# A change to a kernel

A Trainium2 kernel in Tile for eight cores. Each change is traced through the code before it is run; then its result is given, and at the end why.

## The inputs

From the reference program:

~~~python
D_MODEL = 1024
BATCH = 1
SEQ = 1024
DEPTH = 1
CHUNK = 64
N_PREV_CHUNKS = 8
BAND_CHUNKS = N_PREV_CHUNKS + 1
N_HEADS = 16
HEAD_DIM = 64
D_ATTN = N_HEADS * HEAD_DIM
D_CONV = D_MODEL
CONV_WIDTH = 3
MAX_REL = 256
D_FF = 4 * D_MODEL
N_BRANCHES = 2
EPS = 1e-6
NEG_INF = -1e30
kernel_name = "chunk_causal_hybrid_attn_shortconv_block"
_drawn_inputs = setup_float32
def setup_float32(seed: int = 0) -> dict:
    key = jax.random.key(0)
    ks = jax.random.split(key, 20)
    f32 = jnp.float32
    d_in = 3 * D_ATTN + 3 * D_CONV
    return {
        "x": jax.random.normal(ks[0], (BATCH, SEQ, D_MODEL), f32),
        "norm1_g": 1.0 + 0.05 * jax.random.normal(ks[1], (D_MODEL,), f32),
        "w_in": jax.random.normal(ks[2], (D_MODEL, d_in), f32) * D_MODEL ** -0.5,
        "q_norm_g": 1.0 + 0.05 * jax.random.normal(ks[3], (HEAD_DIM,), f32),
        "k_norm_g": 1.0 + 0.05 * jax.random.normal(ks[4], (HEAD_DIM,), f32),
        "rel_bias": 0.5 * jax.random.normal(ks[5], (N_HEADS, 2 * MAX_REL + 1), f32),
        "conv_w": jax.random.normal(ks[6], (CONV_WIDTH, D_CONV), f32) * CONV_WIDTH ** -0.5,
        "conv_b": 0.02 * jax.random.normal(ks[7], (D_CONV,), f32),
        "w_attn_proj": jax.random.normal(ks[8], (D_ATTN, D_MODEL), f32) * D_ATTN ** -0.5,
        "w_conv_proj": jax.random.normal(ks[9], (D_CONV, D_MODEL), f32) * D_CONV ** -0.5,
        "w_gate": jax.random.normal(ks[10], (D_MODEL, N_BRANCHES * D_MODEL), f32) * D_MODEL ** -0.5,
        "b_gate": 0.02 * jax.random.normal(ks[11], (N_BRANCHES * D_MODEL,), f32),
        "w_out": jax.random.normal(ks[12], (D_MODEL, D_MODEL), f32) * D_MODEL ** -0.5,
        "norm2_g": 1.0 + 0.05 * jax.random.normal(ks[13], (D_MODEL,), f32),
        "w_up": jax.random.normal(ks[14], (D_MODEL, D_FF), f32) * D_MODEL ** -0.5,
        "w_down": jax.random.normal(ks[15], (D_FF, D_MODEL), f32) * D_FF ** -0.5,
    }
def setup_float32(seed=0):
    import zlib
    import numpy as np
    out = dict(_drawn_inputs(seed))
    spreads = {}
    factors = {'q_norm_g': 8.0, 'k_norm_g': 8.0, 'conv_b': 5.523, 'b_gate': 8.0}
    for name, (base, spread) in spreads.items():
        noise = np.random.default_rng([zlib.crc32(name.encode()), seed]).standard_normal(out[name].shape)
        drawn = base * np.exp(spread * noise) if base else spread * noise
        out[name] = __import__('jax').numpy.asarray(drawn.astype(out[name].dtype))
    for name, factor in factors.items():
        out[name] = (out[name] * factor).astype(out[name].dtype)
    return out
def setup_inputs():
    return {k: jnp.asarray(v).astype(jnp.bfloat16) for k, v in setup_float32(0).items()}
~~~

## The kernel

This version passes the check below.

~~~python
import concourse.bass as bass
from concourse import mybir
from concourse.masks import make_identity
from concourse.kernels.custom_comms.mesh import (
    tile_mesh_allgather_device,
    tile_mesh_alltoall_device,
)
AF = mybir.ActivationFunctionType
ALU = mybir.AluOpType
BF = mybir.dt.bfloat16
F32 = mybir.dt.float32
GROUPS = [list(range(8))]
EPS = 1e-6
NEG = -1e30
def input_shard_spec():
    every = ("core_a", "core_b", "hbm")
    return {
        "rel_bias": (every, None),
        "conv_w": (None, every),
        "conv_b": (every,),
        "w_gate": (None, every),
        "b_gate": (every,),
    }
def kernel(tc, ins, outs):
    nc = tc.nc
    x, w_in = ins["x"][0], ins["w_in"]
    out = outs[0][0]
    with (
        tc.sbuf_pool(name="const", bufs=1) as cp,
        tc.sbuf_pool(name="work", bufs=2) as wp,
        tc.sbuf_pool(name="weights", bufs=14) as wc,
        tc.psum_pool(name="ps", bufs=2) as ps,
    ):
        def dep(inst, prev, kind, reason):
            tc.add_manual_dep(inst.ins, prev.ins.name,
                              mybir.DependencyInfo(kind, mybir.DependencyReason.DATA), reason=reason)
        bulk = []
        def load(dst, src, behind=None):
            d = nc.sync.dma_start(out=dst, in_=src)
            if behind:
                dep(d, behind, mybir.DependencyClass.Sync, "leave the queue to the exchange")
            depth = 6 if len(bulk) < 18 else 3
            if len(bulk) >= depth:
                dep(d, bulk[-depth], mybir.DependencyClass.Sync, "load pacing")
            bulk.append(d)
        def slot(name):
            return wc.tile([128, 4096], BF, name=name, tag="wch")
        pid = nc.sync.partition_id()
        ppid = nc.gpsimd.partition_id()
        xts = []
        xall = wp.tile([128, 8192], BF, name="xall", tag="xall", bufs=1)
        win_t = [slot("wqkv"), slot("wconv")]
        win = [t[:, 0:3072].rearrange("p (k j c) -> p k j c", k=8, j=3) for t in win_t]
        def load_x(i):
            t = xall[:, i * 1024:(i + 1) * 1024]
            load(t, x[i * 128:(i + 1) * 128, :])
            xts.append(t)
        def load_win(j, a, b):
            load(win[j // 3][:, a:b, j % 3, :],
                 w_in[a * 128:b * 128, bass.ds(pid * 128 + j * 1024, 128)].rearrange("(k p) c -> p k c", p=128))
        load_x(0)
        load_x(1)
        load_win(0, 0, 4)
        load_win(1, 0, 4)
        load_x(2)
        load_win(0, 4, 8)
        load_win(1, 4, 8)
        load_x(3)
        load_win(2, 0, 8)
        for i in range(4, 8):
            load_x(i)
        for j in (4, 5, 3):
            load_win(j, 0, 8)
        wg = [t[:, 3072:4096].rearrange("p (k c) -> p k c", k=4) for t in win_t]
        for a in range(2):
            load(wg[a], ins["w_gate"][a * 512:(a + 1) * 512, :].rearrange("(k p) c -> p k c", p=128))
        x_own = cp.tile([128, 1024], BF, name="x_own")
        def chunk(src, behind=None):
            t = slot("wch")
            p, a, b = src.shape
            v = t[:].rearrange("p (a b) -> p a b", a=a)
            load(v[:, 0:a // 2], src[:, 0:a // 2], behind)
            load(v[:, a // 2:a], src[:, a // 2:a])
            return v
        wz = cp.tile([128, 128], BF, name="wz")
        nc.vector.memset(wz[:], 0.0)
        warm = cp.tile([128, 1], F32, name="warm")
        nc.scalar.activation(warm[:], wz[:, 0:1], AF.Exp)
        prm = cp.tile([22, 128], BF, name="prm")
        nc.scalar.dma_start(out=prm[0:8, :], in_=ins["norm1_g"][:].rearrange("(k p) -> k p", p=128))
        wacc = ps.tile([128, 512], F32, name="wacc", tag="acc")
        for _ in range(36):
            nc.tensor.matmul(wacc[:, 0:128], lhsT=wz[:], rhs=wz[:], start=True, stop=True)
        half = cp.tile([128, 4], F32, name="half")
        nc.vector.memset(half[:], -0.5)
        qn = [cp.tile([128, 3, 128], BF, name=f"qn{b}") for b in range(2)]
        sqs = [cp.tile([128, 4, 65], F32, name=f"sqs{b}") for b in range(2)]
        for b in range(2):
            nc.vector.memset(qn[b][:, 0:2, :], 0.0)
            nc.vector.memset(sqs[b][:, :, 64:65], EPS)
        U = cp.tile([128, 1026], BF, name="U")
        nc.vector.memset(U[:, 0:2], 0.0)
        rbs = cp.tile([2, 512], BF, name="rbs")
        nc.gpsimd.dma_start(out=rbs[:, 0:384], in_=ins["rel_bias"][:, 129:513])
        ident = cp.tile([128, 128], BF, name="ident")
        make_identity(nc, ident[:])
        qkb = cp.tile([128, 2, 64], BF, name="qkb")
        nc.gpsimd.dma_start(out=qkb[:, 0, :], in_=ins["q_norm_g"][:].unsqueeze(0).to_broadcast([128, 64]))
        nc.gpsimd.dma_start(out=qkb[:, 1, :], in_=ins["k_norm_g"][:].unsqueeze(0).to_broadcast([128, 64]))
        nc.vector.tensor_copy(out=rbs[:, 384:512], in_=rbs[:, 383:384].to_broadcast([2, 128]))
        brev = wp.tile([128, 640], F32, name="brev", tag="t", bufs=3)[:].bitcast(BF)
        brev = brev[:, 0:768].rearrange("p (h j) -> p h j", h=2)
        def load_brev():
            for h in range(2):
                r = rbs[h:h + 1, :]
                nc.gpsimd.dma_start(out=brev[:, h, :],
                                    in_=bass.AP(r.tensor, r.offset, [list(r.ap[0]), [1, 128], [1, 384]]))
        prmT = cp.tile([128, 22], F32, name="prmT")
        g1, g2, bgt, cw, cb = prmT[:, 0:8], prmT[:, 8:16], prmT[:, 16:18], prmT[:, 18:21], prmT[:, 21:22]
        hbg = cp.tile([128, 2], F32, name="hbg")
        prm_src = [(8, 16, ins["norm2_g"][:].rearrange("(k p) -> k p", p=128)),
                   (16, 18, ins["b_gate"][:].rearrange("(k p) -> k p", p=128)),
                   (18, 21, ins["conv_w"][:, :]), (21, 22, ins["conv_b"][:].unsqueeze(0))]
        def load_prm():
            a, b, src = prm_src.pop(0)
            nc.gpsimd.dma_start(out=prm[a:b, :], in_=src)
        def prm_T(a, b):
            ptp = ps.tile([128, 1024], BF, name="ptp", tag="att")
            nc.tensor.transpose(ptp[:, 0:b], prm[0:b, :], ident[0:b, 0:b])
            nc.vector.tensor_copy(out=prmT[:, a:b], in_=ptp[:, a:b])
            if b > 16:
                nc.vector.tensor_scalar(out=hbg[:], in0=bgt, scalar1=0.5, scalar2=None, op0=ALU.mult)
        snd_c = cp.tile([128, 8, 128], BF, name="snd_c")
        snd_a = cp.tile([128, 8, 128], BF, name="snd_a")
        hT = wp.tile([128, 8, 1024], BF, name="hT", tag="hT", bufs=1)
        dgs, pss = {}, {}
        def norm1(i):
            ss = wp.tile([128, 2], F32, name="ss", tag="ss", bufs=5)
            nc.scalar.activation(snd_a[:].rearrange("p a b -> p (a b)"), xts[i], AF.Square, scale=1.0 / 32, accum_out=ss[:, 0:1])
            nc.gpsimd.tensor_scalar(out=ss[:, 1:2], in0=ss[:, 0:1], scalar1=EPS, scalar2=None, op0=ALU.add)
            nc.gpsimd.tensor_tensor(out=ss[:, 1:2], in0=ss[:, 1:2], in1=half[:, 0:1], op=ALU.pow)
            dgs[i] = ss
        def diag(i):
            dg = wp.tile([128, 128], BF, name="dg", tag="dg", bufs=2)
            nc.vector.tensor_scalar(out=dg[:], in0=ident[:], scalar1=dgs[i][:, 1:2], scalar2=None, op0=ALU.mult)
            dgs[i] = dg
        def make_hT_mm(i):
            tp = ps.tile([128, 8, 128], F32, name="htp", tag="sc")
            for k in range(8):
                nc.tensor.matmul(tp[:, k, :], lhsT=xts[i][:, k * 128:(k + 1) * 128], rhs=dgs[i][:], start=True, stop=True)
            pss["h", i] = tp
        def make_hT_out(i):
            tp = pss["h", i]
            nc.vector.tensor_tensor(out=hT[:, :, i * 128:(i + 1) * 128], in0=tp[:],
                                    in1=g1.unsqueeze(2).to_broadcast([128, 8, 128]), op=ALU.mult)
        QKT = cp.tile([128, 3, 1024], BF, name="QKT")
        V = cp.tile([128, 8, 128], BF, name="V")
        gqk = cp.tile([128, 64], F32, name="gqk")
        VA = 3
        def qkv_mm(i):
            acc = ps.tile([128, 512], F32, name="qkv", tag="acc")
            n = 256 if i < VA else 384
            for k in range(8):
                nc.tensor.matmul(acc[:, 0:n], lhsT=hT[:, k, i * 128:(i + 1) * 128],
                                 rhs=win[0][:, k].rearrange("p j c -> p (j c)")[:, 0:n], start=(k == 0), stop=(k == 7))
            pss[i] = acc
        def v_first():
            acc = ps.tile([128, 1024], BF, name="vacc", tag="att")[:].bitcast(F32)
            for i in range(VA):
                for k in range(8):
                    nc.tensor.matmul(acc[:, i * 128:(i + 1) * 128], lhsT=hT[:, k, i * 128:(i + 1) * 128],
                                     rhs=win[0][:, k, 2, :], start=(k == 0), stop=(k == 7))
            nc.scalar.copy(V[:, 0:VA, :], acc[:, 0:VA * 128].rearrange("p (a b) -> p a b", a=VA))
        rqs = {}
        def qkv_sq(i):
            acc, sq = pss[i], sqs[i % 2]
            nc.scalar.activation(sq[:, :, 0:64], acc[:, 0:256].rearrange("p (a b) -> p a b", a=4), AF.Square, scale=0.125)
            if i >= VA:
                nc.scalar.copy(V[:, i, :], acc[:, 256:384])
            rq = wp.tile([128, 4], F32, name="rq", tag="rq", bufs=3)
            rqs[i] = rq
        def qkv_sum(i):
            rq, sq = rqs[i], sqs[i % 2]
            nc.vector.tensor_reduce(out=rq[:], in_=sq[:], axis=mybir.AxisListType.X, op=ALU.add)
            nc.gpsimd.tensor_tensor(out=rq[:], in0=rq[:], in1=half[:], op=ALU.pow)
        def qk_norm(i):
            acc, q, rq = pss[i], qn[i % 2], rqs[i]
            for h in range(2):
                nc.vector.scalar_tensor_tensor(out=q[:, h, h * 64:(h + 1) * 64], in0=acc[:, h * 64:(h + 1) * 64],
                                               scalar=rq[:, h:h + 1], in1=gqk[:], op0=ALU.mult, op1=ALU.mult)
            nc.vector.tensor_tensor(out=q[:, 2, :].rearrange("p (h d) -> p h d", h=2),
                                    in0=acc[:, 128:256].rearrange("p (h d) -> p h d", h=2),
                                    in1=rq[:, 2:4].unsqueeze(2).to_broadcast([128, 2, 64]), op=ALU.mult)
        def qk_T(i):
            tp = ps.tile([128, 1024], BF, name="qkt", tag="att")
            for j in range(3):
                nc.tensor.transpose(tp[:, j * 128:(j + 1) * 128], qn[i % 2][:, j, :], ident[:])
            nc.scalar.copy(QKT[:, :, i * 128:(i + 1) * 128], tp[:, 0:384].rearrange("p (j t) -> p j t", j=3))
        bias = cp.tile([128, 2, 640], BF, name="bias")
        def make_bias():
            nc.gpsimd.tensor_copy(out=bias[:, :, 256:640], in_=brev[:, :, ::-1])
            nc.gpsimd.tensor_copy(out=bias[:, :, 0:256], in_=brev[:, :, 383:384].to_broadcast([128, 2, 256]))
            nc.gpsimd.memset(bias[0:64, :, 576:640], NEG)
            nc.gpsimd.memset(bias[64:128, :, 0:64], NEG)
        rcv_c = cp.tile([128, 8, 128], BF, name="rcv_c")
        rcv_a = cp.tile([128, 8, 128], BF, name="rcv_a")
        snd_g = cp.tile([128, 8, 256], BF, name="snd_g")
        rcv_g = cp.tile([128, 16, 128], BF, name="rcv_g")
        cst = {}
        def proj_T(w, j, th, early, mid=None):
            if early:
                acc = ps.tile([128, 1024], F32, name="cacc", tag="sc")[:, 0:512]
            else:
                acc = ps.tile([128, 512], F32, name="cacc", tag="acc")[:]
            for k in range(8):
                nc.tensor.matmul(acc, lhsT=w[k // 4][:, k % 4, j * 128:(j + 1) * 128], rhs=hT[:, k, th * 512:(th + 1) * 512],
                                 start=(k == 0), stop=(k == 7))
                if k == 3:
                    yield
                    if mid:
                        mid()
                    yield
            yield
            cst["acc"] = acc
        wcn = [win_t[1][:, a * 1536:(a + 1) * 1536].rearrange("p (k c) -> p k c", k=4) for a in range(2)]
        def conv_cg(th, early=False):
            yield from proj_T(wcn, 1, th, early)
            cgs = wp.tile([128, 512], F32, name="cgs", tag="f512", bufs=3)
            nc.scalar.copy(cgs[:], cst["acc"])
            cst["cg"] = cgs
        def conv_xc(th, early=False):
            yield from proj_T(wcn, 2, th, early)
            o = th * 512
            nc.vector.tensor_tensor(out=U[:, 2 + o:2 + o + 512], in0=cst["acc"], in1=cst["cg"][:], op=ALU.mult)
            t1 = wp.tile([128, 512], F32, name="t1", tag="f512", bufs=3)
            nc.gpsimd.tensor_scalar(out=t1[:], in0=U[:, o + 2:o + 514], scalar1=cw[:, 2:3], scalar2=cb,
                                    op0=ALU.mult, op1=ALU.add)
            cst["t1"] = t1
        def conv_bg(th, early=False):
            o = th * 512
            def taps():
                t1 = cst["t1"]
                nc.vector.scalar_tensor_tensor(out=t1[:], in0=U[:, o + 1:o + 513], scalar=cw[:, 1:2], in1=t1[:],
                                               op0=ALU.mult, op1=ALU.add)
                nc.vector.scalar_tensor_tensor(out=t1[:], in0=U[:, o:o + 512], scalar=cw[:, 0:1], in1=t1[:],
                                               op0=ALU.mult, op1=ALU.add)
            yield from proj_T(wcn, 0, th, early, taps)
            nc.vector.tensor_tensor(out=snd_c[:, th * 4:th * 4 + 4, :].rearrange("p a b -> p (a b)"),
                                    in0=cst["acc"], in1=cst["t1"][:], op=ALU.mult)
            if th == 1:
                tile_mesh_alltoall_device(tc, rcv_c[:], snd_c[:], "R p S f -> S p R f", replica_groups=GROUPS, stream="c")
        def gate(j, th):
            yield from proj_T(wg, j, th, False)
            tg = wp.tile([128, 512], F32, name="tg", tag="f512", bufs=3)
            nc.scalar.activation(tg[:], cst["acc"], AF.Tanh, bias=hbg[:, j:j + 1], scale=0.5)
            nc.gpsimd.tensor_scalar(out=snd_g[:, th * 4:th * 4 + 4, j * 128:(j + 1) * 128],
                                    in0=tg[:].rearrange("p (a b) -> p a b", a=4), scalar1=0.5, scalar2=0.5,
                                    op0=ALU.mult, op1=ALU.add)
            if j == 1 and th == 1:
                tile_mesh_alltoall_device(tc, rcv_g[:].rearrange("p (r j) f -> p r (j f)", r=8), snd_g[:],
                                          "R p S f -> S p R f", replica_groups=GROUPS, stream="g")
        def drain(g):
            for _ in g:
                pass
        def step(g):
            if g is not None:
                next(g, None)
        def span(qb):
            nk = min(qb + 1, 5)
            return nk, nk * 128
        def score_mm(qb):
            nk, W = span(qb)
            k0 = (qb + 1 - nk) * 128
            scs = []
            for h in range(2):
                sc = ps.tile([128, 1024], F32, name="sc", tag="sc")
                for a in range(0, W, 512):
                    n = min(512, W - a)
                    nc.tensor.matmul(sc[:, a:a + n], lhsT=QKT[:, h, qb * 128:(qb + 1) * 128],
                                     rhs=QKT[:, 2, k0 + a:k0 + a + n], start=True, stop=True)
                scs.append(sc)
            return dict(qb=qb, sc=scs, t=[], nm=[], P=[], rs=wp.tile([128, 2], F32, name="rsum", tag="rsum", bufs=3))
        def score_max(st, h):
            nk, W = span(st["qb"])
            t = wp.tile([128, 640], F32, name="t", tag="t", bufs=3)
            nm = wp.tile([128, 1], F32, name="nm", tag="nm", bufs=4)
            nc.vector.tensor_tensor_reduce(out=t[:, 0:W], in0=st["sc"][h][:, 0:W], in1=bias[:, h, 640 - W:640],
                                           scale=-1.0, scalar=3e38, op0=ALU.add, op1=ALU.min, accum_out=nm[:])
            st["t"].append(t)
            st["nm"].append(nm)
        def score_exp(st, h):
            nk, W = span(st["qb"])
            P = wp.tile([128, 640], BF, name="P", tag="P", bufs=4)
            nc.scalar.activation(P[:, 0:W], st["t"][h][:, 0:W], AF.Exp, bias=st["nm"][h][:], scale=-1.0,
                                 accum_out=st["rs"][:, h:h + 1])
            st["P"].append(P)
        def out_T(st):
            qb = st["qb"]
            tp = ps.tile([128, 512], F32, name="ot", tag="acc")[:].bitcast(BF)
            nc.tensor.transpose(tp[:, 0:128], st["ob"][:].rearrange("p h d -> p (h d)"), ident[:])
            nc.scalar.copy(snd_a[:, qb, :], tp[:, 0:128])
        def attend(pst, st, nst, fill, whole):
            qb = st["qb"]
            nk, W = span(qb)
            if nst:
                score_max(nst, 0)
            if pst:
                out_T(pst)
            at, PTs = [], []
            for h in range(2):
                at.append(ps.tile([128, 1024], BF, name="att", tag="att"))
                for j in range(nk):
                    nc.tensor.transpose(at[h][:, j * 128:(j + 1) * 128], st["P"][h][:, j * 128:(j + 1) * 128], ident[:])
                PTs.append(wp.tile([128, 640], BF, name="PT", tag="PT"))
            nc.vector.tensor_copy(out=PTs[0][:, 0:W], in_=at[0][:, 0:W])
            nc.scalar.copy(PTs[1][:, 0:W], at[1][:, 0:W])
            if nst:
                score_max(nst, 1)
                score_exp(nst, 0)
                score_exp(nst, 1)
            step(fill)
            if whole:
                step(fill)
                step(fill)
            o = at[0][:, 768:1024].bitcast(F32)
            for h in range(2):
                for j in range(nk):
                    nc.tensor.matmul(o[:, h * 64:(h + 1) * 64], lhsT=PTs[h][:, j * 128:(j + 1) * 128],
                                     rhs=V[:, qb + 1 - nk + j, h * 64:(h + 1) * 64],
                                     start=(j == 0), stop=(j == nk - 1))
            rr = wp.tile([128, 2], F32, name="rr", tag="rr")
            nc.vector.reciprocal(rr[:], st["rs"][:])
            st["ob"] = ob = wp.tile([128, 2, 64], BF, name="ob", tag="ob")
            nc.vector.tensor_tensor(out=ob[:], in0=o.rearrange("p (h d) -> p h d", h=2),
                                    in1=rr[:].unsqueeze(2).to_broadcast([128, 2, 64]), op=ALU.mult)
            step(fill)
        wcv = []
        first_mm = []
        def proj_own(w, rcv, a, tag):
            acc = ps.tile([128, 512 if tag == "acc" else 1024], F32, name="pacc", tag=tag)
            acc = acc[:, 0:512].rearrange("p (a b) -> p a b", a=4)
            for j in range(4):
                for k in range(8):
                    mm = nc.tensor.matmul(acc[:, j, :], lhsT=w[k // 4][:, k % 4, (a * 4 + j) * 128:(a * 4 + j + 1) * 128],
                                     rhs=rcv[:, k, :], start=(k == 0), stop=(k == 7))
                    if rcv is rcv_a and not first_mm:
                        first_mm.append(mm)
                yield
            cst["acc"] = acc
        bg1, g00, g10 = conv_bg(1), gate(0, 0), gate(1, 0)
        fills = [conv_cg(1), conv_xc(1), bg1, bg1, g00, g00, g10, g10]
        early = [conv_cg(0, True), conv_xc(0, True), conv_bg(0, True)]
        with tc.manual_schedule():
            norm1(0)
            norm1(1)
            load_brev()
            diag(0)
            prm_T(0, 8)
            st = pst = None
            for s in range(11):
                if s < 8:
                    make_hT_mm(s)
                if 3 <= s:
                    qk_T(s - 3)
                if s + 2 < 8:
                    norm1(s + 2)
                if s in (1, 2, 3):
                    make_hT_out(s)
                if s + 1 < 8:
                    diag(s + 1)
                if s < 8 and s not in (1, 2, 3):
                    make_hT_out(s)
                if s == 1:
                    nc.vector.scalar_tensor_tensor(out=gqk[:], in0=qkb[:, 0, :], scalar=0.125, in1=qkb[:, 1, :],
                                                   op0=ALU.mult, op1=ALU.mult)
                if 2 <= s < 10:
                    qk_norm(s - 2)
                if 1 <= s < 9:
                    qkv_mm(s - 1)
                    if s == VA:
                        v_first()
                    qkv_sq(s - 1)
                    qkv_sum(s - 1)
                if 4 <= s < 10:
                    step(early[(s - 4) // 2])
                    step(early[(s - 4) // 2])
                if 1 <= s < 5:
                    load_prm()
                if s == 5:
                    make_bias()
                if s == 6:
                    prm_T(8, 22)
                if s == 8:
                    st = score_mm(0)
                    for h in range(2):
                        score_max(st, h)
                        score_exp(st, h)
                if s >= 9:
                    nst = score_mm(s - 8)
                    attend(pst, st, nst, fills[s - 9], True)
                    pst, st = st, nst
            nc.gpsimd.tensor_copy(out=x_own[:], in_=xall[:, bass.ds(ppid * 1024, 1024)])
        def rows(w, n):
            r = 1024 // n
            return [chunk(ins[w][k * r:(k + 1) * r, :].rearrange("(k p) c -> p k c", p=128)) for k in range(n)]
        wcv.extend(rows("w_conv_proj", 2))
        wat = rows("w_attn_proj", 2)
        wou = rows("w_out", 2)
        late = wp.tile([128, 8192], BF, name="late", tag="xall", bufs=1)
        def part(a, n):
            return late[:, a * 128:(a + n) * 128].rearrange("p (a b) -> p a b", a=n)
        uT, mc, mT, x2T = part(0, 32), part(32, 8), part(40, 8), part(48, 8)
        x2 = late[:, 7168:8192]
        ENG = mybir.EngineType
        with tc.manual_schedule(engines={ENG.PE, ENG.Activation, ENG.DVE}):
            for qb in range(2, 8):
                nst = score_mm(qb + 1) if qb < 7 else None
                attend(pst, st, nst, fills[qb], False)
                pst, st = st, nst
            out_T(pst)
        tile_mesh_alltoall_device(tc, rcv_a[:], snd_a[:], "R p S f -> S p R f", replica_groups=GROUPS, stream="a")
        with tc.manual_schedule(engines={ENG.PE}):
            for g in (gate(0, 1), gate(1, 1)):
                drain(g)
            ycs = []
            for a in range(2):
                drain(proj_own(wcv, rcv_c, a, "acc"))
                ycs.append(cst["acc"])
            ya = None
            for a in range(2):
                drain(proj_own(wat, rcv_a, a, "sc"))
                s = slice(a * 4, a * 4 + 4)
                nc.vector.tensor_tensor(out=mc[:, s, :], in0=ycs[a], in1=rcv_g[:, 8 + a * 4:12 + a * 4, :], op=ALU.mult)
                m1 = wp.tile([128, 4, 128], BF, name="m1", tag="m1")
                nc.vector.tensor_tensor(out=m1[:], in0=cst["acc"], in1=rcv_g[:, s, :], op=ALU.mult)
                nc.vector.tensor_tensor(out=mT[:, s, :], in0=m1[:], in1=mc[:, s, :], op=ALU.add)
        wu = [chunk(ins["w_up"][:, c * 512:(c + 1) * 512].rearrange("(k p) f -> p k f", p=128)) for c in range(8)]
        ss2 = cp.tile([128, 4], F32, name="ss2")
        xo = ps.tile([128, 2, 512], F32, name="xo", tag="sc")
        def out_mm(n, ks):
            for k in ks:
                nc.tensor.matmul(xo[:, n, :], lhsT=mT[:, k, :], rhs=wou[k // 4][:, k % 4, n * 512:(n + 1) * 512],
                                 start=(k == 0), stop=(k == 7))
        def up_mm(acc, c, ks):
            for f in range(4):
                for k in ks:
                    nc.tensor.matmul(acc[:, f * 128:(f + 1) * 128], lhsT=wu[c][:, k, f * 128:(f + 1) * 128],
                                     rhs=x2T[:, k, :], start=(k == 0 and f == 0), stop=(k == 7 and f == 3))
        def x2_add(n):
            cs = slice(n * 512, (n + 1) * 512)
            nc.vector.tensor_tensor(out=x2[:, cs], in0=xo[:, n, :], in1=x_own[:, cs], op=ALU.add)
        def x2_T(n):
            tp = ps.tile([128, 1024], BF, name="x2t", tag="att")
            for k in range(4):
                nc.tensor.transpose(tp[:, k * 128:(k + 1) * 128], x2[:, (n * 4 + k) * 128:(n * 4 + k + 1) * 128], ident[:])
            ks = slice(n * 4, n * 4 + 4)
            nc.vector.tensor_tensor(out=x2T[:, ks, :], in0=tp[:, 0:512].rearrange("p (a b) -> p a b", a=4),
                                    in1=g2[:, ks].unsqueeze(2).to_broadcast([128, 4, 128]), op=ALU.mult)
        uaccs = [ps.tile([128, 512], F32, name="uacc", tag="acc") for _ in range(2)]
        with tc.manual_schedule(engines={ENG.PE, ENG.DVE}):
            out_mm(0, range(8))
            x2_add(0)
            out_mm(1, range(4))
            x2_T(0)
            out_mm(1, range(4, 8))
            x2_add(1)
            up_mm(uaccs[0], 0, range(4))
            x2_T(1)
            up_mm(uaccs[1], 1, range(4))
            up_mm(uaccs[0], 0, range(4, 8))
            up_mm(uaccs[1], 1, range(4, 8))
        for n in range(2):
            nc.scalar.activation(snd_c[:, n * 4:n * 4 + 4, :].rearrange("p a b -> p (a b)"), x2[:, n * 512:(n + 1) * 512], AF.Square, accum_out=ss2[:, n:n + 1])
        r2 = cp.tile([128, 1], F32, name="r2")
        nc.vector.tensor_tensor(out=ss2[:, 2:3], in0=ss2[:, 0:1], in1=ss2[:, 1:2], op=ALU.add)
        nc.vector.tensor_scalar(out=ss2[:, 3:4], in0=ss2[:, 2:3], scalar1=1.0 / 1024, scalar2=EPS,
                                op0=ALU.mult, op1=ALU.add)
        nc.vector.reciprocal(r2[:], ss2[:, 3:4])
        for c in range(8):
            if c < 2:
                acc = uaccs[c]
            else:
                acc = ps.tile([128, 512], F32, name="uacc", tag="acc")
                up_mm(acc, c, range(8))
            r = wp.tile([128, 512], F32, name="r", tag="f512", bufs=3)
            nc.scalar.activation(r[:], acc[:], AF.Relu)
            nc.vector.tensor_tensor(out=uT[:, c * 4:c * 4 + 4, :].rearrange("p a b -> p (a b)"), in0=r[:], in1=r[:],
                                    op=ALU.mult)
        wds = [[chunk(ins["w_down"][c * 2048:(c + 1) * 2048, b * 256:(b + 1) * 256].rearrange("(k p) f -> p k f", p=128),
                      first_mm[0] if b == 0 and c == 0 else None) for c in range(2)] for b in range(4)]
        full_t = wp.tile([128, 8192], BF, name="full", tag="hT", bufs=1)
        pieces = ((0, 256), (256, 256), (512, 256), (768, 128), (896, 128))
        fulls = [full_t[:, 8 * c0:8 * (c0 + w)].rearrange("p (r f) -> p r f", r=8) for c0, w in pieces]
        with tc.collective(replica_groups=GROUPS, shared_outs=fulls, sems=len(pieces)) as cc:
            for (c0, w), full, sem in zip(pieces, fulls, cc.sems):
                cs = slice(c0, c0 + w)
                acc = ps.tile([128, 512], F32, name="dacc", tag="acc")
                for kk in range(32):
                    nc.tensor.matmul(acc[:, 0:w], lhsT=uT[:, kk, :],
                                     rhs=wds[c0 // 256][kk // 16][:, kk % 16, c0 % 256:c0 % 256 + w],
                                     start=(kk == 0), stop=(kk == 31))
                ob = wp.tile([128, 256], BF, name="obuf", tag="obuf", bufs=5)
                nc.vector.scalar_tensor_tensor(out=ob[:, 0:w], in0=acc[:, 0:w], scalar=r2[:], in1=x2[:, cs],
                                               op0=ALU.mult, op1=ALU.add)
                inc = cc.remote_dma_broadcast_einops(full, ob[:, 0:w], remote_sem=sem, repeat="R p f -> S p R f")
                cc.wait_inc(sem, inc, acquire=[full])
                nc.scalar.dma_start(out=out[:, cs].rearrange("(r p) f -> p r f", p=128), in_=full)
~~~

## The check

Each version is built for the chip and then run in the instruction-level simulator with its race detector on. The run must end, and the outputs must be finite and agree with the reference within bounds. A version can fail by a data race, a semaphore race, a deadlock, NaN or inf, wrong values, a read of memory that it has not written, or a refusal by the build. The simulator fills memory that was never written with NaN and refuses most reads of bytes that still belong to an earlier tile. Tile gives a tile its slot at its first write; tiles of one tag take their slots in the order in which the code first writes them, while other ready work may be reordered; a deadlock over slots is found when the kernel is built.

## Change 1, to the kernel above

~~~diff
--- before.py
+++ after.py
@@ -71,9 +71,9 @@
             load_x(i)
         for j in (4, 5, 3):
             load_win(j, 0, 8)
-        wg = [t[:, 3072:4096].rearrange("p (k c) -> p k c", k=4) for t in win_t]
-        for a in range(2):
-            load(wg[a], ins["w_gate"][a * 512:(a + 1) * 512, :].rearrange("(k p) c -> p k c", p=128))
+        wg_t = cp.tile([128, 2, 4, 256], BF, name="wg")
+        wg = [wg_t[:, a] for a in range(2)]
+        load(wg_t[:].rearrange("p a k c -> p (a k) c"), ins["w_gate"][:, :].rearrange("(k p) c -> p k c", p=128))
         x_own = cp.tile([128, 1024], BF, name="x_own")
         def chunk(src, behind=None):
             t = slot("wch")
@@ -204,8 +204,6 @@
             nc.gpsimd.memset(bias[64:128, :, 0:64], NEG)
         rcv_c = cp.tile([128, 8, 128], BF, name="rcv_c")
         rcv_a = cp.tile([128, 8, 128], BF, name="rcv_a")
-        snd_g = cp.tile([128, 8, 256], BF, name="snd_g")
-        rcv_g = cp.tile([128, 16, 128], BF, name="rcv_g")
         cst = {}
         def proj_T(w, j, th, early, mid=None):
             if early:
@@ -253,11 +251,12 @@
             yield from proj_T(wg, j, th, False)
             tg = wp.tile([128, 512], F32, name="tg", tag="f512", bufs=3)
             nc.scalar.activation(tg[:], cst["acc"], AF.Tanh, bias=hbg[:, j:j + 1], scale=0.5)
-            nc.gpsimd.tensor_scalar(out=snd_g[:, th * 4:th * 4 + 4, j * 128:(j + 1) * 128],
+            nc.gpsimd.tensor_scalar(out=part(0, 16).rearrange("p (s j) f -> p s (j f)", j=2)[:, th * 4:th * 4 + 4, j * 128:(j + 1) * 128],
                                     in0=tg[:].rearrange("p (a b) -> p a b", a=4), scalar1=0.5, scalar2=0.5,
                                     op0=ALU.mult, op1=ALU.add)
             if j == 1 and th == 1:
-                tile_mesh_alltoall_device(tc, rcv_g[:].rearrange("p (r j) f -> p r (j f)", r=8), snd_g[:],
+                tile_mesh_alltoall_device(tc, part(16, 16).rearrange("p (r j) f -> p r (j f)", r=8),
+                                          part(0, 16).rearrange("p (s j) f -> p s (j f)", s=8),
                                           "R p S f -> S p R f", replica_groups=GROUPS, stream="g")
         def drain(g):
             for _ in g:
@@ -349,7 +348,8 @@
             cst["acc"] = acc
         bg1, g00, g10 = conv_bg(1), gate(0, 0), gate(1, 0)
         fills = [conv_cg(1), conv_xc(1), bg1, bg1, g00, g00, g10, g10]
-        early = [conv_cg(0, True), conv_xc(0, True), conv_bg(0, True)]
+        cg0, xc0, bg0 = conv_cg(0, True), conv_xc(0, True), conv_bg(0, True)
+        early_at = {4: (cg0,), 5: (cg0, xc0), 6: (xc0, bg0), 7: (bg0,)}
         with tc.manual_schedule():
             norm1(0)
             norm1(1)
@@ -362,10 +362,12 @@
                     make_hT_mm(s)
                 if 3 <= s:
                     qk_T(s - 3)
-                if s + 2 < 8:
+                if s + 2 < 8 and s not in (1, 2):
                     norm1(s + 2)
                 if s in (1, 2, 3):
                     make_hT_out(s)
+                if s == 2:
+                    qkv_sum(0)
                 if s + 1 < 8:
                     diag(s + 1)
                 if s < 8 and s not in (1, 2, 3):
@@ -380,10 +382,13 @@
                     if s == VA:
                         v_first()
                     qkv_sq(s - 1)
-                    qkv_sum(s - 1)
-                if 4 <= s < 10:
-                    step(early[(s - 4) // 2])
-                    step(early[(s - 4) // 2])
+                    if s in (1, 2):
+                        norm1(s + 2)
+                    if s > 1:
+                        qkv_sum(s - 1)
+                for e in early_at.get(s, ()):
+                    step(e)
+                    step(e)
                 if 1 <= s < 5:
                     load_prm()
                 if s == 5:
@@ -409,6 +414,7 @@
         late = wp.tile([128, 8192], BF, name="late", tag="xall", bufs=1)
         def part(a, n):
             return late[:, a * 128:(a + n) * 128].rearrange("p (a b) -> p a b", a=n)
+        rcv_g = part(16, 16)
         uT, mc, mT, x2T = part(0, 32), part(32, 8), part(40, 8), part(48, 8)
         x2 = late[:, 7168:8192]
         ENG = mybir.EngineType
@@ -417,16 +423,15 @@
                 nst = score_mm(qb + 1) if qb < 7 else None
                 attend(pst, st, nst, fills[qb], False)
                 pst, st = st, nst
+            drain(gate(0, 1))
             out_T(pst)
         tile_mesh_alltoall_device(tc, rcv_a[:], snd_a[:], "R p S f -> S p R f", replica_groups=GROUPS, stream="a")
         with tc.manual_schedule(engines={ENG.PE}):
-            for g in (gate(0, 1), gate(1, 1)):
-                drain(g)
+            drain(gate(1, 1))
             ycs = []
             for a in range(2):
                 drain(proj_own(wcv, rcv_c, a, "acc"))
                 ycs.append(cst["acc"])
-            ya = None
             for a in range(2):
                 drain(proj_own(wat, rcv_a, a, "sc"))
                 s = slice(a * 4, a * 4 + 4)
@@ -436,10 +441,10 @@
                 nc.vector.tensor_tensor(out=mT[:, s, :], in0=m1[:], in1=mc[:, s, :], op=ALU.add)
         wu = [chunk(ins["w_up"][:, c * 512:(c + 1) * 512].rearrange("(k p) f -> p k f", p=128)) for c in range(8)]
         ss2 = cp.tile([128, 4], F32, name="ss2")
-        xo = ps.tile([128, 2, 512], F32, name="xo", tag="sc")
+        xo = [ps.tile([128, 1024], F32, name="xo", tag="sc") for _ in range(2)]
         def out_mm(n, ks):
             for k in ks:
-                nc.tensor.matmul(xo[:, n, :], lhsT=mT[:, k, :], rhs=wou[k // 4][:, k % 4, n * 512:(n + 1) * 512],
+                nc.tensor.matmul(xo[n][:, 0:512], lhsT=mT[:, k, :], rhs=wou[k // 4][:, k % 4, n * 512:(n + 1) * 512],
                                  start=(k == 0), stop=(k == 7))
         def up_mm(acc, c, ks):
             for f in range(4):
@@ -448,7 +453,7 @@
                                      rhs=x2T[:, k, :], start=(k == 0 and f == 0), stop=(k == 7 and f == 3))
         def x2_add(n):
             cs = slice(n * 512, (n + 1) * 512)
-            nc.vector.tensor_tensor(out=x2[:, cs], in0=xo[:, n, :], in1=x_own[:, cs], op=ALU.add)
+            nc.vector.tensor_tensor(out=x2[:, cs], in0=xo[n][:, 0:512], in1=x_own[:, cs], op=ALU.add)
         def x2_T(n):
             tp = ps.tile([128, 1024], BF, name="x2t", tag="att")
             for k in range(4):
~~~

### Trace

1. The hunks, in the diff's order.
 - `wg` moves from columns 3072:4096 of the two `win_t` slots to `wg_t`, a const tile of [128,2,4,256] BF, filled by one load.
 - `snd_g` and `rcv_g` (const) disappear.
 - `gate` writes `part(0, 16)` of `late`, and its exchange goes from `part(0, 16)` to `part(16, 16)`.
 - `early` becomes `early_at` = {4: cg0; 5: cg0, xc0; 6: xc0, bg0; 7: bg0}.
 - `norm1(s + 2)` for s = 1, 2 moves after `qkv_sq`; `qkv_sum(0)` moves to s = 2.
 - The early steps are taken from `early_at`, two per entry.
 - `rcv_g = part(16, 16)` is defined after `late`.
 - `gate(0, 1)` is drained before the last `out_T`; `ya` goes.
 - `xo` becomes two tiles of tag "sc", used in columns 0:512.

2. `wg_t`: does the single load put w_gate where `proj_T` reads it? Row block k of 8 lands in `(a k)`, so block 5 is a=1, k=1, and the reader takes `w[k // 4][:, k % 4, ...]` = `wg[1][:, 1]`. The last block, 7, is a=1, k=3. Each column range j*128 lies within 256. The names agree. Bytes per partition: 4096 added, 4096 + 4096 removed, so the const pool shrinks.

3. `gate` names `part`, which is bound after the first manual block. Is it called earlier? s = 9 and 10 run fills[0] and fills[1], which are conv generators; g00 is fills[4], stepped at qb = 4. `late` and `part` are bound by then.

4. `late` shares tag "xall", one slot, with `xall`. Could its first write wait for ever? The readers of `xall` are the Squares of `norm1`, the matmuls of `make_hT_mm`, and the copy into `x_own`; all are written before the first gate write, and none depends on `late`. The first gate write, at qb = 5, waits for them and then proceeds.

5. Overlap inside `late`: snd_g is blocks 0–15, rcv_g 16–31, `mc` 32–39, `mT` 40–47, `x2T` 48–55, x2 at 7168 (blocks 56–63). `uT` covers 0–31 and is written in the up loop, after the `rcv_g` multiplications and the exchange in the code. It is the same tile, so those accesses are tracked as write after read. The exchange's view `(r j) f -> r (j f)` gives [128,8,256] on both sides, which matches the old shape.

6. Moved statistics. norm1(2) runs at s = 0, diag(2) at s = 1. norm1(3) runs at s = 1 after `qkv_sq(0)`, diag(3) at s = 2. norm1(4) runs at s = 2, diag(4) at s = 3. Each diag follows its norm. `qkv_sum(0)` at s = 2 reads sqs[0], written at s = 1, and precedes `qk_norm(0)` in the same trip. For s = 2 the later `qkv_sum(1)` uses sqs[1]. At s = 8, sum(7) still runs, and norm(7) is at s = 9.

7. PSUM tag "sc", two slots. htp4 takes A, the cacc of cg0 takes B, htp5 takes A after `make_hT_out(4)`. At s = 5 cg0's steps finish with the `cgs` copy, which frees B before xc0's first matmul. At s = 6, htp6 takes A, xc0 ends, bg0 takes B. At s = 7 htp7 takes A and bg0 ends. At s = 8 `score_mm(0)` takes both. No cycle appears.

8. Do the early generators read only hT that exists? For th = 0 they need columns 0:512, so make_hT_out(0..3); the last is emitted at s = 3, before s = 4. This closes for hT.

9. The generators' other operands: `conv_xc` ends with `scalar1=cw[:, 2:3], scalar2=cb`, that is columns 20 and 21 of `prmT`. Who writes them? `prm_T(a, b)` does `nc.vector.tensor_copy(out=prmT[:, a:b], ...)`. The call `prm_T(0, 8)` covers only columns 0–7. The call `prm_T(8, 22)` stands under `if s == 6:`, at the end of the trip, after the early steps.

10. Count xc0's steps. `proj_T` yields at k = 3, again after `mid`, and once after the loop. So step 1 ends at k = 3, step 2 after `mid`, step 3 after k = 7, and step 4 sets `cst["acc"]` and runs the U product and the GpSimd `tensor_scalar`. In the passing code xc0 was `early[1]`: steps 1–2 at s = 6, steps 3–4 at s = 7, after `prm_T(8, 22)`. In the new code steps 1–2 fall at s = 5 and steps 3–4 at s = 6. Within s = 6 the loop `for e in early_at.get(s, ())` comes before `if s == 6: prm_T(8, 22)`.

11. Could the dependency tracking still order the read behind the write? Dependencies come from the access history as instructions are traced. When the `tensor_scalar` is traced, columns 20–21 have no writer, so no wait is made for one; the later copy becomes a write after a read and must follow it. The read therefore meets unwritten bytes on every schedule. `prmT` already has its slot through `prm_T(0, 8)`, so the tile itself is live.

12. The same trip steps bg0 twice. Step 2 calls `taps`, which reads `cw[:, 1:2]` and `cw[:, 0:1]`, columns 19 and 18, also before `prm_T(8, 22)`. So the whole th = 0 convolution uses unwritten parameters. The bytes hold the fill NaN, and `t1` would carry it into `snd_c[:, 0:4]`. Other users, such as th = 1 of the conv and `hbg` of the gates, come after s = 6.

13. The rest. `xo[0]` and `xo[1]` are two "sc" tiles; their former holders are the two `pacc` tiles read by the `m1` products, whose results feed mT before `out_mm`, so the slots free up. `gate(0, 1)` before the last `out_T` uses "acc" slots with the Tanh as reader; nothing there depends on that `out_T`.

14. Weighing: the slot, overlap and scheduling places close. The parameter read at s = 6 does not, and it is certain on every schedule, because `prm_T(8, 22)` is traced after it. The first thing met is a read of `prmT` columns 18–21 that nothing has written; NaN further on is only its consequence. The forecast is a failure by a read of never-written memory, with NaN as the nearest alternative label.

Verdict before the run: it reads memory that it has not written, or goes out of bounds (chance of passing: 3 in 100).

### Result

The version read memory that it had not written, or went out of bounds.

~~~text
concourse.bass_interp.WorkerFailure: Worker process crashed during simulation: 1 (exit code 1), 2 (exit code 1), 3 (exit code 1), 4 (exit code 1), 5 (exit code 1), 6 (exit code 1), 7 (exit code 1), 8 (exit code 1)
Worker 1 raised RuntimeError: Attempt to read data for sbuf tensor prmT_199 (id: 24) accessed memory that's uninitialized
(The other workers' errors are in this exception's `raised`, and on stderr.)
~~~

## Trying a fix

Steps 9 to 12 found this fault: `prmT_199` is the tile whose columns 18–21 `prm_T(8, 22)` fills only after xc0 and bg0 read them at s = 6. The repair has to put that call ahead of the early steps of the same trip.

~~~diff
--- before.py
+++ after.py
@@ -387,4 +387,6 @@
                     if s > 1:
                         qkv_sum(s - 1)
+                if s == 6:
+                    prm_T(8, 22)
                 for e in early_at.get(s, ()):
                     step(e)
@@ -394,6 +396,4 @@
                 if s == 5:
                     make_bias()
-                if s == 6:
-                    prm_T(8, 22)
                 if s == 8:
                     st = score_mm(0)
~~~

All four `load_prm` calls are traced by s = 4, so the transpose finds rows 0–21 written, and `prmT` is complete before `t1` and `taps` read it. The two "att" slots still rotate: `ptp` follows `qkt` of the same trip, whose predecessor is already copied out. The remaining risk is a fault that the first one hid, most likely in the gate exchange now placed inside `late`; its ranges and its order against `uT` appear sound, so a pass is likely. Chance of passing: 86 in 100.

The patched version passed the check.

The run confirms that the reordered parameters reach the first-half convolution and that `late`, `early_at` and the gate exchange pass the check together; the patched version was not run on a chip. The patch cures the fault and gives up no part of the change; in trip 6 TensorE only meets the parameter transpose before the early matmuls. By the code, a call at s = 5, after the last `load_prm()`, would also serve (not run). The two hunks were run only together.

## Why change 1 failed

The rule comes from the code and the language's tracing of dependencies: a read traced before its writer gets no wait on it. In the passing kernel `xc0` ended at s = 7 and `bg0` ran at s = 8 and 9, both after `prm_T(8, 22)`. The result on a chip would be harmed too: by the code, the first half of the convolution would use whatever bytes SBUF held (not run).

The trace in hindsight. The forecast was right. Step 10 decided it, and steps 9 and 11 supply the missing writer and the missing wait. Recounted: 4096 bytes added and 8192 removed, columns 18 to 21, the first gate write at qb = 5, and four steps per generator all agree. The result settles step 14's choice between an unwritten read and NaN: the checker stopped at the read. Step 12's NaN in `snd_c` was not reached. Steps 4, 5, 7 and 13 found no second fault, and the patched version passed.

To carry over. When generator steps are moved to earlier trips of a hand-ordered loop, count the yields to find the trip in which each operand is first read, and check that its writer, here a transposed parameter tile, is called earlier in that order.
